# A change to a kernel

A Trainium2 kernel in raw Bass. Each change is traced through the code before it is run; then its result is given, and at the end why.

## The inputs

From the reference program:

~~~python
D_MODEL = 1024
BATCH = 1
SEQ = 512
DEPTH = 2
GRID_W = 64
CTX_LEN = 256
N_Q_HEADS = 8
N_KV_HEADS = 2
GROUP = N_Q_HEADS // N_KV_HEADS
HEAD_DIM = 64
ATTN_WIDTH = N_Q_HEADS * HEAD_DIM
KV_WIDTH = N_KV_HEADS * HEAD_DIM
CONV_WIDTH = D_MODEL - ATTN_WIDTH
IN_WIDTH = ATTN_WIDTH + 2 * KV_WIDTH + 2 * CONV_WIDTH
CONV_KERNEL = 31
CONV_PAD = CONV_KERNEL // 2
WINDOW = 128
BLOCK_Q = 128
SPAN = BLOCK_Q + 2 * WINDOW
D_FF = -(-8 * D_MODEL // (3 * 256)) * 256
ROPE_BASE = 10000.0
ROPE_HALF = HEAD_DIM // 2
ROPE_FREQS = HEAD_DIM // 4
EPS = 1e-6
NEG_INF = -1e30
SCALE = HEAD_DIM ** -0.5
kernel_name = "hybrid_swa_conformer_dit"
_drawn_inputs = setup_inputs
def setup_inputs(seed: int = 0) -> dict:
    key = jax.random.key(seed)
    ks = jax.random.split(key, 20)
    f32 = jnp.float32
    nrm = lambda k, shape, s: jax.random.normal(k, shape, f32) * s
    return {
        "x": nrm(ks[0], (BATCH, SEQ, D_MODEL), 1.0),
        "c": nrm(ks[1], (BATCH, D_MODEL), 1.0),
        "ctx": nrm(ks[2], (BATCH, CTX_LEN, D_MODEL), 1.0),
        "c_ctx": nrm(ks[3], (D_MODEL,), 1.0),
        "w_ada": nrm(ks[4], (DEPTH, D_MODEL, 6 * D_MODEL), D_MODEL ** -0.5),
        "b_ada": nrm(ks[5], (DEPTH, 6 * D_MODEL), 0.02),
        "g_mix": 1.0 + nrm(ks[6], (DEPTH, D_MODEL), 0.05),
        "w_in": nrm(ks[7], (DEPTH, D_MODEL, IN_WIDTH), D_MODEL ** -0.5),
        "attn_sink": nrm(ks[8], (DEPTH, N_Q_HEADS), 1.0),
        "w_dw": nrm(ks[9], (DEPTH, CONV_KERNEL, CONV_WIDTH), CONV_KERNEL ** -0.5),
        "b_dw": nrm(ks[10], (DEPTH, CONV_WIDTH), 0.02),
        "ln_g": 1.0 + nrm(ks[11], (DEPTH, CONV_WIDTH), 0.05),
        "ln_b": nrm(ks[12], (DEPTH, CONV_WIDTH), 0.02),
        "g_attn_out": 1.0 + nrm(ks[13], (DEPTH, ATTN_WIDTH), 0.05),
        "g_conv_out": 1.0 + nrm(ks[14], (DEPTH, CONV_WIDTH), 0.05),
        "w_out": nrm(ks[15], (DEPTH, D_MODEL, D_MODEL), D_MODEL ** -0.5),
        "g_ffn": 1.0 + nrm(ks[16], (DEPTH, D_MODEL), 0.05),
        "w_gate_up": nrm(ks[17], (DEPTH, D_MODEL, 2 * D_FF), D_MODEL ** -0.5),
        "w_down": nrm(ks[18], (DEPTH, D_FF, D_MODEL), D_FF ** -0.5),
        "g_final": 1.0 + nrm(ks[19], (D_MODEL,), 0.05),
    }
def setup_inputs(seed=0):
    import zlib
    import numpy as np
    out = dict(_drawn_inputs(seed))
    spreads = {}
    factors = {'attn_sink': 8.0, 'b_dw': 3.931, 'ln_b': 5.275}
    for name, (base, spread) in spreads.items():
        noise = np.random.default_rng([zlib.crc32(name.encode()), seed]).standard_normal(out[name].shape)
        drawn = base * np.exp(spread * noise) if base else spread * noise
        out[name] = __import__('jax').numpy.asarray(drawn.astype(out[name].dtype))
    for name, factor in factors.items():
        out[name] = (out[name] * factor).astype(out[name].dtype)
    return out
~~~

## The kernel

This version passes the check below. Parts that the changes do not touch are left out, as marked.

~~~python
import math
from contextlib import ExitStack
import numpy as np
import concourse.bass as bass
from concourse import mybir
F32, F32R, BF16 = mybir.dt.float32, mybir.dt.float32r, mybir.dt.bfloat16
ALU, ACT, AX = mybir.AluOpType, mybir.ActivationFunctionType, mybir.AxisListType
P = 128
D = 1024
DT = D // P
DEPTH = 2
N, L = 512, 256
T = N + L
TB, NB, LB = T // P, N // P, L // P
HEADS, KV, HD = 8, 2, 64
GRP = HEADS // KV
AW = HEADS * HD
CW = D - AW
CT = CW // P
TAPS = 31
PAD = TAPS // 2
HC = N + 2
HW = HC + L + 2
# ... lines 24 to 28 left out
SCALE = HD ** -0.5
MASKED = -1e30
MODS = 6
AG = 3
AGW = MODS * D // AG
CC = N + PAD
# ... lines 35 to 51 left out
FIRST, USES = {}, {}
# ... lines 53 to 74 left out
        self.engine, self.sem, self.n = engine, sem, 0
# ... lines 76 to 79 left out
def hybrid_backbone(nc, xT, params, w_ada, w_conv, w_mix, w_out, w_gu, w_dn0, w_dn1, w_dn2,
                    rope, ident_in, masks_in, out):
    with ExitStack() as ctx:
        def sb(name, shape, dt=F32):
            return ctx.enter_context(nc.sbuf_tensor(name, shape, dt))
        def sem(name):
            return ctx.enter_context(nc.semaphore(name))
# ... lines 87 to 96 left out
        ssum = sb("ssum", [P, T])
        sq = [sb(f"sq{j}", [P, T]) for j in range(2)]
        tmp = [sb(f"tmp{j}", [P, T]) for j in range(2)]
        act_out = sb("act_out", [P, T])
        rs = sb("inv_root", [P, T])
        shifted = sb("shift_product", [P, 2, 2])
# ... lines 103 to 107 left out
        mod = sb("mod", [P, DEPTH, MODS * DT, 2])
# ... lines 109 to 112 left out
        ident = sb("ident", [P, P])
        identb = sb("identb", [P, P], BF16)
        maskb = sb("maskb", [P, 2, P], BF16)
        mean_col = sb("mean_col", [P, 2])
        ones = sb("ones", [P, P])
# ... lines 118 to 123 stand in the diff
        psums = sb("psums", [P, 4])
        eps = sb("eps", [P, 1])
        sum_mark = sb("sum_mark", [P, 1])
        with ExitStack() as h_scope:
            hH = h_scope.enter_context(nc.sbuf_tensor("h_high", [P, DT, HW], F32R))
            hL = h_scope.enter_context(nc.sbuf_tensor("h_low", [P, DT, HW], F32R))
            with ExitStack() as s:
                z = s.enter_context(nc.sbuf_tensor("z_padded", [P, CT, ZW], F32))
                cv = s.enter_context(nc.sbuf_tensor("conv", [P, CT, T], F32))
                K2 = s.enter_context(nc.sbuf_tensor("k_stacked", [P, KV, 2, T], F32R))
                Q2 = s.enter_context(nc.sbuf_tensor("q_stacked", [P, HEADS, T], F32R))
            with ExitStack() as s:
                conv_high = s.enter_context(nc.sbuf_tensor("conv_high", [P, CT, ZW], F32R))
                conv_low = s.enter_context(nc.sbuf_tensor("conv_low", [P, CT, T], F32R))
                s.enter_context(nc.sbuf_tensor("gap_k_stacked", [P, KV * 2 * T], F32))
                attn_high = s.enter_context(nc.sbuf_tensor("attn_high", [P, CT, T], F32R))
                attn_low = s.enter_context(nc.sbuf_tensor("attn_low", [P, CT, T], F32R))
            with ExitStack() as s:
                s.enter_context(nc.sbuf_tensor("gap_z_conv", [P, CT * (ZW + T)], F32))
                s.enter_context(nc.sbuf_tensor("gap_k", [P, KV * 2 * T + HEADS * T - 2 * SH * RW], F32))
# ... lines 144 to 146 left out
            with ExitStack() as s:
                s.enter_context(nc.sbuf_tensor("gap_conv", [P, CT * (ZW + T)], F32))
                ada_in_u = s.enter_context(nc.sbuf_tensor("ada_in_u", [P, AGW], F32))
            with ExitStack() as s:
                s.enter_context(nc.sbuf_tensor("gap_ff", [P, 2 * max(CHUNKS) * T], F32))
# ... lines 152 to 155 left out
        with ExitStack() as s:
            prob = s.enter_context(nc.sbuf_tensor("prob", [P, 3, 5 * P], F32))
            V = s.enter_context(nc.sbuf_tensor("v_tokens", [P, TB, KV * HD], F32))
            s.enter_context(nc.sbuf_tensor("gap", [P, CT * HW - 5 * P * 3 - TB * KV * HD], F32))
            aT = s.enter_context(nc.sbuf_tensor("attn_out", [P, CT, T], F32))
            s.enter_context(nc.sbuf_tensor("gap2", [P, CT * (HW - T)], F32))
            PT = s.enter_context(nc.sbuf_tensor("probT", [P, 2, 5, GRP, P], F32))
        bank = ctx.enter_context(nc.psum_tensor("banks", [P, 8, 512], F32))
        wide = bank[:].rearrange("p b n -> p (b n)")
        ADA, SMALL, BC, PTB = 4, 5, 6, 4
        probs = [prob[:, 0, :], prob[:, 1, :], prob[:, 2, :], act_out[:, 0:5 * P]]
        def score_place(u, keys):
            at = 1024 * (u % 2) + (P if len(keys) == 5 else 0)
# ... lines 169 to 174 left out
        zr_in = [sem(f"z_shifted_in{j}") for j in range(2)]
        y_out = sem("out_stored")
        w_high, w_low = sem("w_high_ready"), sem("w_low_ready")
        gemm = sem("gemm_tile_done")
        slot_free = [sem(f"slot_read_out{j}") for j in range(2)]
        consts, cond_ok, casts_ok, nsink_ok = sem("constants_set"), sem("cond_ready"), sem("casts_ready"), sem("neg_sink_ready")
        ada_mm, ada_rowed = sem("ada_unit_done"), sem("ada_rows_copied")
        ada_read = sem("ada_tile_added")
        ada_tr, ada_cols = sem("ada_rows_transposed"), sem("ada_columns_ready")
        sum_ok, tok_mm, tok_root = sem("feature_sum_ready"), sem("token_mean_done"), sem("token_root_done")
        diag_ok, bc_ok = sem("diagonal_ready"), sem("stat_broadcast_done")
        sq_ok, sq_used = sem("square_ready"), sem("square_added")
        high_ok, h_ok, rs_ok = sem("h_high_ready"), sem("h_tile_ready"), sem("inv_root_ready")
        sh_high, sh_ok, sh_out = sem("shift_high_ready"), sem("shift_ready"), sem("gated_tile_ready")
# ... lines 189 to 195 stand in the diff
        pt_ps, pt_ok = sem("prob_transposed"), sem("probT_ready")
        pv_ok, a_ok = sem("pv_done"), sem("attn_group_ready")
        ln_d, ln_y, ln_s = sem("conv_centred"), sem("conv_scaled"), sem("conv_silu_done")
        conv_sum, conv_hi, conv_lo = sem("conv_sum_ready"), sem("conv_high_ready"), sem("conv_low_ready")
        an_ok = sem("attn_normalised")
        ff_high, ff_low = sem("ff_high_ready"), sem("ff_low_ready")
        y_ok = sem("out_tile_ready")
        dve_self, pool_self = sem("dve_self"), sem("pool_self")
        def col(name, i, layer=0):
            o = (layer * LAYER_COLS if name not in ("g_final", "cond") else 0) + OFF[name] + i
            return par[:, o:o + 1]
        def streams(context):
            return [(0, N, 0)] + ([(N, T, 1)] if context else [])
        def hcols(a, b):
            return slice(a, b) if a < N else slice(a + HC - N, b + HC - N)
        def mod_cols(context):
            return [(0, 0, N), (1, HC, HW)] if context else [(0, 0, N // 2), (1, N // 2, HC)]
# ... lines 213 to 222 left out
        STATS = [(l, s) for l in range(DEPTH) for s in ("n1", "mean", "var", "cn", "an", "n2")] + [(DEPTH, "n1")]
        sum_index = {s: i for i, s in enumerate([s for s in STATS if s[1] in ("n1", "an", "n2")])}
        conv_sum_index = {s: i for i, s in enumerate([s for s in STATS if s[1] in ("mean", "var", "cn")])}
        stat_index = {s: i for i, s in enumerate(STATS)}
# ... lines 227 to 239 left out
        group_index = {g: i for i, g in enumerate(groups)}
        ADA_IN = {(0, "u"): 1, (0, "qkv"): 2, (0, "gu0"): 3, (0, "gu1"): 4, (0, "dn1"): 5}
# ... lines 242 to 245 left out
        def gates_before(layer, where):
            return layer * (CT + FT) + (CT if where == "gu" else 0)
        def ada_units(layer, name, block):
# ... lines 249 to 256 stand in the diff
                place = k % 2
                uses[place] += 1
                second = {ADA_IN[0, "u"]: ada_in_u[:], ADA_IN[0, "qkv"]: ada_in_qkv}.get(g, ada_in_ff[:])
# ... lines 260 to 317 left out
        def _(pe):
# ... lines 319 to 334 left out
            def ada_turn(g):
                pe.wait_ge(ada_rowed, g + 1)
                for j in range(4):
                    last = nc.tensor.transpose(bank[:, SMALL, P * j:P * j + P], ada_row[g][:, P * j:P * j + P], ident[:])
                last.then_inc(ada_tr, 1)
# ... lines 340 to 344 left out
            def stat_tokens(key, blocks):
                sum_ready(key)
                width = mean_col[:, 0:1] if key[1] in ("n1", "n2") else mean_col[:, 1:2]
                for b in range(blocks):
                    last = mm(bank[:, SMALL, b:b + 1], ssum[:, P * b:P * b + P], width, start=True, stop=True)
                last.then_inc(tok_mm, 1)
            def stat_broadcast(key, blocks):
                if key[1] == "mean":
                    sum_ready(key)
                    pe.wait_ge(conv_ok, (CT - 1) * (key[0] + 1))
                    lat, con = ssum[:, 0:N], ssum[:, N:T]
                else:
                    pe.wait_ge(diag_ok, root_index[key] + 1)
                    if key[1] == "cn":
                        pe.wait_ge(a_ok, group_index[key[0], len(queries(key[0])) - 1] + 1)
                    if key[1] == "an":
                        pe.wait_ge(rs_ok, rs_index[key[0], "cn"] + 1)
                    lat, con = scratch[:, 0:N], scratch[:, N:T]
                last = mm(bank[:, BC, 0:N], ones[:], lat, start=True, stop=True)
                if blocks > NB:
                    last = mm(bank[:, BC + 1, 0:L], ones[:], con, start=True, stop=True)
                last.then_inc(bc_ok, 1)
# ... lines 367 to 380 left out
            def gemm_block(layer, name, i, j, ktiles, rhsH, rhsL, cols, ready=None, after=()):
                pe.wait_ge(w_low, i * 2 + (2 * FIRST[layer, name] + j + 1))
                if not isinstance(i, int) or USES[layer, name] + i > 0:
                    pe.wait_ge(slot_free[j], i + USES[layer, name])
                tile_product(j, 0, j, ktiles, rhsH, rhsL, 0, cols, ready, after)
# ... lines 386 to 446 left out
            def attention(layer, blocks):
                qs = queries(layer)
                order = [(q, i) for q in range(len(qs)) for i in range(GRP)]
                unit0 = GRP * group_index[layer, 0]
                def scores(n):
                    q, i = order[n]
# ... lines 453 to 462 stand in the diff
                    parts, at = [], first
                    for tiles in KEY_TILES[b]:
                        parts += [(at, P * len(tiles), Q2[:, g * GRP + i, P * b:P * b + P],
                                   key_columns(K2[:, g, part, :], tiles)) for part in range(2)]
                        at += P * len(tiles)
                    if b < NB:
                        place, m0, m1 = MASK_AT[b][0], *MASK_AT[b][1:]
                        parts.append((first + P * place, P * (m1 - m0), identb[:],
                                      maskb[:, m0:m1, :].rearrange("p m t -> p (m t)")))
                    in_bank = [at // 512 for at, *_ in parts]
                    for m, (at, w, lhs, rhs) in enumerate(parts):
                        last = mm(wide[:, at:at + w], lhs, rhs, start=in_bank[m] not in in_bank[:m],
                                  stop=in_bank[m] not in in_bank[m + 1:], skip_group_check=True)
                    last.then_inc(s_ok, 1)
                def turn(n):
# ... lines 478 to 486 left out
                    last.then_inc(pt_ps, 1)
                def values(q, m):
                    g, b, keys = qs[q]
                    n = group_index[layer, q]
                    if m == 0:
                        pe.wait_ge(pt_ok, GRP * (n + 1))
                        if q == 0:
                            pe.wait_ge(rs_ok, rs_index[layer, "var"] + 1)
                        if n >= 2:
                            pe.wait_ge(a_ok, n - 1)
                    for odd in range(2):
                        last = mm(bank[HD * odd:HD * odd + HD, BC + n % 2, 0:2 * P], V[:, keys[m], HD * g:HD * g + HD],
                                  PT[:, n % 2, m, 2 * odd:2 * odd + 2, :].rearrange("p h q -> p (h q)"),
# ... lines 500 to 515 stand in the diff
                        scores(n + 4)
                    if n >= GRP:
                        q = n // GRP - 1
                        for m in range(len(qs[q][2])):
# ... lines 520 to 532 left out
            for layer in range(DEPTH):
                context = layer == 0
                blocks = TB if context else NB
                pe.wait_ge(sh_ok, 2 * layer + 1)
                phase(layer, "u", DT, hH, hL, mod_cols(context), (h_ok, h_index[layer, "n1"]),
# ... lines 538 to 545 stand in the diff
                            ada_unit(u)
                        if ("qkv", 2 * i + j) in CONV_AFTER:
# ... lines 548 to 557 stand in the diff
                out_phase(layer, "oa", blocks)
                pe.wait_ge(sh_ok, 2 * layer + 2)
                for c, tiles in enumerate(CHUNKS):
                    phase(layer, f"gu{c}", DT, hH, hL, mod_cols(context), (h_ok, h_index[layer, "n2"]) if c == 0 else None,
# ... lines 562 to 566 left out
        def _(act):
            f = nc.scalar.activation
            def split_high(layer, name, i, j):
                step = 4 if name in ("oa", "ob") else 2
                done = 2 * USES[layer, name] + (2 * j + 2 if step == 4 else j + 1)
                act.wait_ge(gemm, i * step + done)
                act.wait_ge(raw_in[j], i * 16 + 16 * (FIRST[layer, name] + 2))
                k = ktiles_after(layer, name, i)
                f(wH[j][:, 0:k, :], raw[j][:, 0:k, :], ACT.Copy).then_inc(w_high, 1)
# ... lines 576 to 579 left out
            def square(series, layer, k, src):
                n = sq_index[layer, series] + k
                if n >= 2:
                    act.wait_ge(sq_used, n - 1)
                w = src.shape[-1]
                f(sq[n % 2][:, 0:w], src, ACT.Square).then_inc(sq_ok, 1)
            def root(key, blocks):
                act.wait_ge(tok_mm, root_index[key] + 1)
                f(per_tok[:, 0, 0:blocks], bank[:, SMALL, 0:blocks], ACT.Sqrt, bias=eps[:]).then_inc(tok_root, 1)
            def copy_root(key, width):
                act.wait_ge(bc_ok, stat_index[key] + 1)
                f(rs[:, 0:width], wide[:, 512 * BC:512 * BC + width], ACT.Copy).then_inc(rs_ok, 1)
# ... lines 592 to 599 left out
            def ada_rows(g):
# ... lines 601 to 603 left out
                f(ada_row[g], bank[:, ADA, :], ACT.Copy).then_inc(ada_rowed, 1)
            def ada_after(layer, name):
                if (layer, name) in ADA_IN and name in ON_PE:
                    ada_rows(ADA_IN[layer, name])
            def conv_copy(layer, k, width):
# ... lines 609 to 618 stand in the diff
                        f(cv[:, k, 0:width], z[:, k, 0:width], ACT.Silu, bias=col("ln_b", k, layer),
                          scale=col("ln_g", k, layer)).then_inc(ln_s, 1)
                elif n in (8, 9, 10, 11):
# ... lines 622 to 624 left out
                elif n in (12, 13, 14, 15):
                    k = n - 12
                    f(conv_high[:, k, 0:width], cv[:, k, 0:width], ACT.Copy, scale=col("g_conv", k, layer)).then_inc(conv_hi, 1)
            def attention(layer, width):
                qs = queries(layer)
                order = [(q, i) for q in range(len(qs)) for i in range(GRP)]
                unit0 = GRP * group_index[layer, 0]
                def exponential(n):
                    u, (q, i) = unit0 + n, order[n]
                    w, c = P * len(qs[q][2]), u % 4
                    act.wait_ge(max_ok, u + 1)
                    if u >= 4:
                        act.wait_ge(pt_ps, u - 3)
                    f(probs[u % 4][:, 0:w], score_place(u, qs[q][2]), ACT.Exp,
                      bias=nmax[:, c:c + 1], scale=SCALE, accum_out=psums[:, c:c + 1])
                    f(esink[:, c:c + 1], col("sink", qs[q][0] * GRP + i, layer), ACT.Exp,
                      bias=nmax[:, c:c + 1]).then_inc(exp_ok, 1)
                def prob_turned(n):
                    u, (q, i) = unit0 + n, order[n]
                    group = group_index[layer, q]
                    if n >= 2 * GRP:
                        act.wait_ge(pv_ok, group - 1)
                    w = len(qs[q][2])
# ... lines 648 to 660 stand in the diff
            act.wait_ge(consts, 5)
            f(cond[:, :, 0:2], par[:, OFF["cond"]:OFF["cond"] + 2 * DT].rearrange("p (k v) -> p k v", v=2),
              ACT.Silu).then_inc(cond_ok, 1)
# ... lines 664 to 669 left out
            f(maskb[:].rearrange("p m t -> p (m t)"), act_out[:, 0:2 * P], ACT.Copy).then_inc(casts_ok, 1)
# ... lines 671 to 679 left out
            for layer in range(DEPTH):
# ... lines 681 to 685 left out
                for i in range(PAIRS_OF["u"]):
# ... lines 687 to 690 left out
                    act.wait_ge(slot_free[1], USES[layer, "u"] + i + 1)
                    if CT * layer + i:
                        act.wait_ge(z_ok, CT * layer + i)
                    for a, b, v in streams(context):
                        last = f(act_out[:, a:b], tmp[1][:, a:b], ACT.Sigmoid, bias=shifted[:, 1, v:v + 1])
# ... lines 696 to 727 stand in the diff
                act.wait_ge(a_ok, group_index[layer, len(queries(layer)) - 1] + 1)
                for k in range(CT):
                    square("an", layer, k, aT[:, k, 0:width])
                copy_root((layer, "cn"), width)
                for t in range(DT):
# ... lines 733 to 736 left out
                    if t == 5:
                        for k in range(CT):
                            act.wait_ge(an_ok, CT * layer + k + 1)
                            f(attn_high[:, k, 0:width], aT[:, k, 0:width], ACT.Copy).then_inc(high_ok, 1)
# ... lines 741 to 799 left out
        def _(dve):
            chain = Chain(dve, dve_self)
            tt, stt, ts = nc.vector.tensor_tensor, nc.vector.scalar_tensor_tensor, nc.vector.tensor_scalar
            def f32(ap):
                return ap.bitcast(F32)
            def split_low(layer, name, i, j):
                dve.wait_ge(w_high, i * 2 + (2 * FIRST[layer, name] + j + 3))
                k = ktiles_after(layer, name, i)
                tt(wL[j][:, 0:k, :], raw[j][:, 0:k, :], f32(wH[j][:, 0:k, :]), ALU.subtract).then_inc(w_low, 1)
            def add_square(series, layer, k, width):
                n = sq_index[layer, series] + k
                dve.wait_ge(sq_ok, n + 1)
                if k:
                    dve.wait_ge(sq_used, n)
                    tt(ssum[:, 0:width], ssum[:, 0:width], sq[n % 2][:, 0:width], ALU.add).then_inc(sq_used, 1)
                else:
# ... lines 816 to 822 stand in the diff
                chain.link(nc.vector.reciprocal(per_tok[:, 1, 0:blocks], per_tok[:, 0, 0:blocks]))
                for b in range(blocks):
                    last = ts(diag[:, b, :], ident[:], per_tok[:, 1, b:b + 1], None, ALU.mult)
                last.then_inc(diag_ok, 1)
# ... lines 827 to 838 left out
            def scale_product(slot, context):
                src, like = product(slot, context)
                nc.vector.tensor_copy(shifted[:, slot, :], shift_cols(slot))
                tt(like(tmp[slot]), src, like(rs), ALU.mult).then_inc(slot_free[slot], 1)
            def ada_columns(g):
                layer, gg = g // AG, g % AG
# ... lines 845 to 851 left out
                if gg != 1:
                    which = gg // 2
                    vec = 1 if gg == 0 else 4
                    o = layer * LAYER_COLS + OFF["g_mix" if which == 0 else "g_ffn"]
                    for v in range(2):
# ... lines 857 to 863 stand in the diff
            def ada_multiply(unit):
                g, k = unit
# ... lines 866 to 878 left out
            def update(layer, slot, use, gate, t, context):
                dve.wait_ge(slot_free[slot], use)
# ... lines 881 to 884 left out
                last.then_inc(slot_free[slot], 1)
            def gate_out(layer, name, t, context):
                n = DT * layer + t
                dve.wait_ge(gemm, 2 * USES[layer, name] + t + 1)
                if n >= 2:
                    dve.wait_ge(x_added, n - 1)
                for a, b, v in streams(context):
# ... lines 892 to 901 stand in the diff
                    dve.wait_ge(s_ok, u + 1)
                    nc.vector.reduce_max(mx[:, c:c + 1], score_place(u, qs[q][2]), AX.X).then_inc(row_ok, 1)
                def neg_max(n):
                    u, (q, i) = unit0 + n, order[n]
# ... lines 906 to 909 left out
                def add_sink(n):
                    u, c = unit0 + n, (unit0 + n) % 4
                    dve.wait_ge(exp_ok, u + 1)
                    tt(psums[:, c:c + 1], psums[:, c:c + 1], esink[:, c:c + 1], ALU.add).then_inc(sink_ok, 1)
# ... lines 914 to 922 left out
                def group_out(q):
                    (g, b, _), n = qs[q], group_index[layer, q]
                    dve.wait_ge(pv_ok, n + 1)
                    nc.vector.tensor_copy(aT[:, 2 * g:2 * g + 2, P * b:P * b + P],
# ... lines 927 to 933 stand in the diff
                        row_max(n + 4)
                    if 0 <= n + 2 < len(order):
                        invert(n + 2)
                    if n + 4 < len(order):
# ... lines 938 to 943 stand in the diff
                        stt(out=conv_low[:, k, 0:width], in0=cv[:, k, 0:width], scalar=col("g_conv", k, layer),
                            in1=f32(conv_high[:, k, 0:width]), op0=ALU.mult, op1=ALU.subtract).then_inc(conv_lo, 1)
                    if n % GRP == 0 and n >= 2 * GRP:
# ... lines 947 to 960 stand in the diff
                if context:
                    ts(r[:, N:T], r[:, N:T], shifted[:, j, 1:2], None, ALU.add)
                stt(out=rot[:, 0:N], in0=rot[:, 0:N], scalar=shifted_rot[:, 0:1], in1=sinT[:], op0=ALU.add, op1=ALU.mult)
# ... lines 964 to 969 stand in the diff
                ts(nsink[:, layer, :], par[:, o:o + HEADS], -1.0, None, ALU.mult).then_inc(nsink_ok, 1)
            for k in range(DT):
# ... lines 972 to 976 left out
            for j in range(2):
                dve.wait_ge(w_high, j + 1)
                tt(wL[j][:], raw[j][:], f32(wH[j][:]), ALU.subtract).then_inc(w_low, 1)
# ... lines 980 to 983 left out
            for layer in range(DEPTH):
# ... lines 985 to 989 left out
                def taps(first, last):
                    if first == 0:
                        dve.wait_ge(zpad, layer + 1)
                    for j in range(first, last):
                        for a, b, v in streams(context):
                            at = (CC if v else 0) + j
# ... lines 996 to 1004 left out
                def u_pair(i):
# ... lines 1006 to 1011 left out
                    dve.wait_ge(gemm, 2 * use + 2)
                    scale_product(1, context)
                    split_low(layer, "u", i, 1)
                    dve.wait_ge(slot_free[0], use + 1)
                    dve.wait_ge(gate_ok, i + gates_before(layer, "u") + 1)
                    for a, b, v in streams(context):
                        at = PAD if a == 0 else CC + PAD
                        last = stt(out=z[:, i, at:at + b - a], in0=tmp[0][:, a:b], scalar=shifted[:, 0, v:v + 1],
                                   in1=act_out[:, a:b], op0=ALU.add, op1=ALU.mult)
                    last.then_inc(z_ok, 1)
                    dve.wait_ge(z_ok, CT * layer + i + 1)
                for i in range(PAIRS_OF["u"]):
# ... lines 1024 to 1064 stand in the diff
                    add_square("an", layer, k, width)
                sum_done("an", layer, CT)
                dve.wait_ge(rs_ok, rs_index[layer, "cn"] + 1)
                for t in range(DT):
# ... lines 1069 to 1073 left out
                    if t == 4:
                        dve.wait_ge(bc_ok, stat_index[layer, "an"] + 1)
                        for k in range(CT):
                            stt(out=aT[:, k, 0:width], in0=aT[:, k, 0:width], scalar=col("g_attn", k, layer),
                                in1=wide[:, 512 * BC:512 * BC + width], op0=ALU.mult, op1=ALU.mult).then_inc(an_ok, 1)
# ... lines 1079 to 1253 left out
    blocks = np.stack([np.concatenate([w[:, P * k:P * k + P, o:o + P] for k in ks], axis=2)
                       for o, ks in zip(outs, k_tiles)], axis=1)
# ... lines 1256 to 1265 left out
def host_constants():
# ... lines 1267 to 1274 left out
    rope = np.stack([np.cos(ang), sign * np.sin(ang)]).astype(np.float32)
    q, k = np.arange(P)[:, None], np.arange(P)[None, :]
    masks = np.concatenate([np.where(k >= q, 0.0, MASKED), np.where(k <= q, 0.0, MASKED)], axis=1).astype(np.float32)
    return rope, np.eye(P, dtype=np.float32), masks
def kernel(**inputs):
# ... lines 1280 to 1288 left out
        table.append(a["w_dw"][l][:, 0:P].T)
    table.append(cols(a["g_final"]))
# ... lines 1291 to 1297 stand in the diff
    w_out = np.ascontiguousarray(wo.transpose(0, 3, 1, 2, 4, 5).reshape(DEPTH, 2, 4, P, 2 * CT * P))
    gu = [o for i in range(FT) for o in (P * i, D_FF + P * i)]
# ... lines 1300 to 1305 left out
    rope, ident, masks = host_constants()
# ... lines 1307 to 1319 left out
~~~

## The check

Each version is built for the chip and then run in the instruction-level simulator with its race detector on. The run must end, and the outputs must be finite and agree with the reference within bounds. A version can fail by a data race, a semaphore race, a deadlock, NaN or inf, wrong values, a read of memory that it has not written, or a refusal by the build. The simulator fills memory that was never written with NaN and refuses most reads of bytes that still belong to an earlier tile. The race detector takes semaphore waits and drains, with what follows from them, as order. Queue order serves between TensorE's matmuls and transposes, except in the row-tile case below; on another engine it does not order a compute instruction's write after an earlier compute instruction's read, whatever the distance. It also counts as data races, when nothing orders them, two engines on one PSUM bank and 32-partition quadrant, reads included; two matmuls from different row tiles of one tiling mode into one bank and quadrant; and two Pool instructions in which different Q7 cores both read or both write the same 16 partitions, the cores being counted from each operand's start partition. A wait on an engine's compute instruction covers its earlier compute instructions. Most reads of SBUF or PSUM bytes last written under another tensor's name are refused, padding included.

## Change 1, to the kernel above

~~~diff
--- before.py
+++ after.py
@@ -118,6 +118,7 @@
         pick = sb("pick_stream", [P, 2, 32])
         per_tok = sb("per_tok", [P, 2, TB])
         mx = sb("row_max", [P, 4])
+        marks = sb("marks", [P, 2])
         nmax = sb("neg_max", [P, 4])
         nsink = sb("nsink", [P, DEPTH, HEADS])
         esink = sb("esink", [P, 4])
@@ -189,7 +190,8 @@
         x_added, gate_ok, z_ok, ff_ok = sem("x_tile_added"), sem("gate_ready"), sem("z_ready"), sem("ff_product_ready")
         conv_mm, conv_ok, zpad = sem("conv_sums_done"), sem("conv_tile_copied"), sem("z_padding_zero")
         conv0_ok = sem("conv_tile0_ready")
-        r_ok, qk_high, qk_ok = sem("rope_done"), sem("qk_high_ready"), sem("qk_ready")
+        r_ok, qk_high, q_ok = sem("rope_done"), sem("qk_high_ready"), sem("q_ready")
+        k_low, k_ok = sem("k_low_ready"), sem("k_ready")
         v_ok, v_tr, v_ready = sem("v_copied"), sem("v_transposed"), sem("v_ready")
         s_ok, max_ok, exp_ok, prob_ok = sem("scores_done"), sem("max_ready"), sem("exp_ready"), sem("prob_ready")
         row_ok, sink_ok, recip_ok = sem("row_max_ready"), sem("sink_added"), sem("inv_sum_ready")
@@ -249,8 +251,11 @@
             if (layer, name) not in ADA_IN:
                 return []
             blocks = 2 * PAIRS_OF[name]
-            at = (0, 1, 1, 2, 3, 3, 4, 5) if name == "qkv" else [blocks // DT * k for k in range(DT)]
+            at = (0, 1, 1, 2, 2, 3, 3, 4) if name == "qkv" else [blocks // DT * k for k in range(DT)]
             return [(ADA_IN[layer, name], k) for k in range(DT) if at[k] == block]
+        V_TILE, LAST_Q = 4, 5
+        ROPE_INDEX = {0: 0, 1: 1, 2: 2, 3: 3, LAST_Q: 4}
+        TURNED_BY_DVE = (8, 9)
         ADA_PLACES, uses, last_use = {}, [0, 0], [(ada_mm, DT), (ada_mm, DT)]
         for g in range(1, 2 * AG):
             for k in range(DT):
@@ -453,10 +458,13 @@
                     g, b, keys = qs[q]
                     u = unit0 + n
                     if n == 0:
-                        pe.wait_ge(qk_ok, 5 * (layer + 1))
+                        pe.wait_ge(k_ok, layer + 1)
+                        pe.wait_ge(q_ok, CT * layer + 2)
                         pe.wait_ge(conv_ok, (CT - 1) * (layer + 1))
-                        for j in range(2):
-                            pe.wait_ge(slot_free[j], USES[layer, "ob"])
+                    if n < 2:
+                        pe.wait_ge(slot_free[n], USES[layer, "ob"])
+                    if i == 0 and q == len(qs) // 2:
+                        pe.wait_ge(q_ok, CT * (layer + 1))
                     if u >= 2:
                         pe.wait_ge(exp_ok, u - 1)
                     first = 1024 * (u % 2) + (P if len(keys) == 5 else 0)
@@ -500,16 +508,21 @@
                                   start=(m == 0), stop=(m == len(keys) - 1), tile_position=(0, HD * odd))
                     if m == len(keys) - 1:
                         last.then_inc(pv_ok, 1)
-                scores(0)
+                turn_last = layer == 0
+                gemm_block(layer, "qkv", 2, 1, DT, hH, hL, mod_cols(blocks == TB),
+                           after=[(0, lambda: stat_tokens((layer, "var"), blocks)), (4, lambda: scores(0))])
+                if turn_last:
+                    ada_turn(ADA_IN[layer, "qkv"])
+                scores(1)
+                stat_broadcast((layer, "var"), blocks)
+                scores(2)
                 pe.wait_ge(v_ok, layer + 1)
                 pe.wait_ge(ada_cols, AG * (layer + 1))
                 for b in range(TB):
                     last = nc.tensor.transpose(wide[:, 512 * PTB + P * b:512 * PTB + P * b + P],
-                                               tmp[1][:, P * b:P * b + P], ident[:])
+                                               tmp[0][:, P * b:P * b + P], ident[:])
                 last.then_inc(v_tr, 1)
-                for n in range(1, 4):
-                    scores(n)
-                stat_broadcast((layer, "var"), blocks)
+                scores(3)
                 for n in range(len(order)):
                     turn(n)
                     if n + 4 < len(order):
@@ -538,8 +551,10 @@
                       (layer, "n1") if layer else None, TB)
                 for i in range(PAIRS_OF["qkv"]):
                     for j in range(2):
+                        if 2 * i + j == LAST_Q:
+                            break
                         turn = i + j == 0 and (layer, "qkv") in TURN_IN
-                        keys_or_values = 2 * i + j in (0, 5)
+                        keys_or_values = 2 * i + j in (0, V_TILE)
                         gemm_block(layer, "qkv", i, j, DT, hH, hL, mod_cols(context or keys_or_values),
                                    after=[(DT - 1, lambda: ada_turn(TURN_IN[layer, "qkv"]))] if turn else ())
                         for u in ada_units(layer, "qkv", 2 * i + j):
@@ -548,10 +563,6 @@
                             conv_tile(layer, CONV_AFTER["qkv", 2 * i + j])
                         if 2 * i + j == 1:
                             stat_broadcast((layer, "mean"), blocks)
-                        if 2 * i + j == 4:
-                            stat_tokens((layer, "var"), blocks)
-                if (layer, "qkv") in ADA_IN:
-                    ada_turn(ADA_IN[layer, "qkv"])
                 attention(layer, blocks)
                 stat_tokens((layer, "cn"), blocks)
                 out_phase(layer, "ob", blocks)
@@ -609,10 +620,16 @@
                 act.wait_ge(conv_mm, (CT - 1) * layer + k)
                 f(cv[:, k, 0:width], wide[:, 512 * BC:512 * BC + width], ACT.Identity, bias=col("b_dw", k, layer))\
                     .then_inc(conv_ok, 1)
+            def q_high(layer, t, width):
+                head, j = 2 * (ROPE_INDEX[t] - 1), t % 2
+                act.wait_ge(r_ok, 5 * layer + ROPE_INDEX[t] + 1)
+                f(Q2[0:HD, head, 0:width], tmp[j][0:HD, 0:width], ACT.Copy)
+                f(Q2[HD:P, head + 1, 0:width], tmp[j][HD:P, 0:width], ACT.Copy).then_inc(qk_high, 1)
             def conv_norm(layer, n, width):
-                if n == 0:
-                    act.wait_ge(slot_free[1], USES[layer, "ob"])
-                    copy_root((layer, "var"), width)
+                if n in (0, 1):
+                    split_high(layer, "qkv", 2, n)
+                elif n == 5:
+                    q_high(layer, LAST_Q, width)
                 elif n == 7:
                     for k in range(CT):
                         act.wait_ge(ln_y, CT * layer + k + 1)
@@ -648,13 +665,17 @@
                     act.wait_ge(pt_ps, u + 1)
                     f(PT[:, group % 2, 0:w, i % 2 * 2 + i // 2, :],
                       wide[:, 512 * PTB:512 * PTB + P * w].rearrange("p (k q) -> p k q", k=w), ACT.Copy).then_inc(pt_ok, 1)
-                act.wait_ge(v_tr, layer + 1)
-                f(V[:], wide[:, 512 * PTB:512 * PTB + T].rearrange("p (t c) -> p t c", t=TB), ACT.Copy).then_inc(v_ready, 1)
                 for n in range(-3, len(order)):
-                    if n >= 0:
+                    if n >= 0 and n not in TURNED_BY_DVE:
                         prob_turned(n)
                     if n + 3 < len(order):
                         exponential(n + 3)
+                    if n == -2:
+                        act.wait_ge(slot_free[1], USES[layer, "ob"])
+                        copy_root((layer, "var"), width)
+                        act.wait_ge(v_tr, layer + 1)
+                        f(V[:], wide[:, 512 * PTB:512 * PTB + T].rearrange("p (t c) -> p t c", t=TB), ACT.Copy)\
+                            .then_inc(v_ready, 1)
                     if n >= 0:
                         conv_norm(layer, n, width)
             act.wait_ge(par_in, 16)
@@ -696,32 +717,31 @@
                     last.then_inc(gate_ok, 1)
                 ada_after(layer, "u")
                 conv_copy(layer, 2, width)
-                for i in range(3):
-                    for j in range(2):
-                        split_high(layer, "qkv", i, j)
-                        t = 2 * i + j
-                        if 0 < t < 5:
-                            act.wait_ge(r_ok, 5 * layer + t + 1)
-                            f(Q2[0:HD, 2 * t - 2, 0:width], tmp[j][0:HD, 0:width], ACT.Copy)
-                            f(Q2[HD:P, 2 * t - 1, 0:width], tmp[j][HD:P, 0:width], ACT.Copy).then_inc(qk_high, 1)
-                        elif t == 0:
-                            act.wait_ge(r_ok, 5 * layer + t + 1)
-                            for g in range(KV):
-                                for half in range(2):
-                                    last = f(K2[HD * half:HD * half + HD, g, 0, :], tmp[0][HD * g:HD * g + HD, :], ACT.Copy)
-                            last.then_inc(qk_high, 1)
-                            conv_copy(layer, CT - 1, width)
-                        else:
-                            act.wait_ge(slot_free[1], USES[layer, "qkv"] + 3)
-                            for a, b, v in streams(True):
-                                last = f(tmp[1][:, a:b], tmp[1][:, a:b], ACT.Identity, bias=shifted[:, 1, v:v + 1])
-                            last.then_inc(v_ok, 1)
-                        if t == 2:
-                            for k in range(CT):
-                                act.wait_ge(ln_d, CT * layer + k + 1)
-                                square("var", layer, k, z[:, k, 0:width])
-                        if t == 4:
-                            root((layer, "var"), blocks)
+                for t in range(V_TILE):
+                    split_high(layer, "qkv", t // 2, t % 2)
+                    if t == 2:
+                        for k in range(CT):
+                            act.wait_ge(ln_d, CT * layer + k + 1)
+                            square("var", layer, k, z[:, k, 0:width])
+                    if t:
+                        q_high(layer, t, width)
+                    else:
+                        act.wait_ge(r_ok, 5 * layer + 1)
+                        for g in range(KV):
+                            for half in range(2):
+                                last = f(K2[HD * half:HD * half + HD, g, 0, :], tmp[0][HD * g:HD * g + HD, :], ACT.Copy)
+                        last.then_inc(qk_high, 1)
+                        conv_copy(layer, CT - 1, width)
+                        act.wait_ge(k_low, layer + 1)
+                        for g in range(KV):
+                            other = HD * (1 - g)
+                            last = f(K2[other:other + HD, g, 1, :], K2[HD * g:HD * g + HD, g, 1, :].bitcast(F32), ACT.Copy)
+                        last.then_inc(k_ok, 1)
+                act.wait_ge(slot_free[0], USES[layer, "qkv"] + 3)
+                for a, b, v in streams(True):
+                    last = f(tmp[0][:, a:b], tmp[0][:, a:b], ACT.Identity, bias=shifted[:, 0, v:v + 1])
+                last.then_inc(v_ok, 1)
+                root((layer, "var"), blocks)
                 ada_after(layer, "qkv")
                 attention(layer, width)
                 root((layer, "cn"), blocks)
@@ -816,7 +836,7 @@
                     nc.vector.tensor_copy(ssum[:, 0:width], sq[n % 2][:, 0:width]).then_inc(sq_used, 1)
             def sum_done(series, layer, tiles):
                 dve.wait_ge(sq_used, sq_index[layer, series] + tiles)
-                nc.vector.tensor_copy(mx[:, 0:1], ssum[:, 0:1]).then_inc(sum_ok, 1)
+                nc.vector.tensor_copy(marks[:, 0:1], ssum[:, 0:1]).then_inc(sum_ok, 1)
             def diagonal(key, blocks):
                 n = root_index[key] + 1
                 dve.wait_ge(tok_root, n)
@@ -857,7 +877,7 @@
                         last = stt(out=gain[:, layer, which, :, v], in0=mod[:, layer, vec * DT:(vec + 1) * DT, v],
                                    scalar=1.0, in1=par[:, o:o + DT], op0=ALU.add, op1=ALU.mult)
                     chain.link(last)
-                nc.vector.tensor_copy(mx[:, 1:2], mod[:, layer, 16 * gg, 0:1]).then_inc(ada_cols, 1)
+                nc.vector.tensor_copy(marks[:, 1:2], mod[:, layer, 16 * gg, 0:1]).then_inc(ada_cols, 1)
             def ada_after(layer, name):
                 if (layer, name) in ADA_IN:
                     ada_columns(ADA_IN[layer, name])
@@ -892,10 +912,18 @@
                     last = stt(out=tmp[t % 2][:, a:b], in0=bank[:, 2 * (t % 2) + (a >= N), 0:b - a],
                                scalar=mod[:, layer, 2 * DT + t, v:v + 1], in1=rs[:, a:b], op0=ALU.mult, op1=ALU.mult)
                 last.then_inc(slot_free[t % 2], 1)
-            def attention(layer, width):
+            def attention(layer, width, context):
                 qs = queries(layer)
                 order = [(q, i) for q in range(len(qs)) for i in range(GRP)]
                 unit0 = GRP * group_index[layer, 0]
+                def prob_turned(n):
+                    u, (q, i) = unit0 + n, order[n]
+                    group, w = group_index[layer, q], len(qs[q][2])
+                    dve.wait_ge(pv_ok, group - 1)
+                    dve.wait_ge(pt_ps, u + 1)
+                    nc.vector.tensor_copy(PT[:, group % 2, 0:w, i % 2 * 2 + i // 2, :],
+                                          wide[:, 512 * PTB:512 * PTB + P * w].rearrange("p (k q) -> p k q", k=w))\
+                        .then_inc(pt_ok, 1)
                 def row_max(n):
                     u, (q, _) = unit0 + n, order[n]
                     c = u % 4
@@ -927,7 +955,11 @@
                                           bank[:, BC + n % 2, 0:2 * P].rearrange("p (h q) -> p h q", h=2)).then_inc(a_ok, 1)
                 row_max(0)
                 neg_max(0)
+                rope_product(layer, LAST_Q, context)
+                ada_after(layer, "qkv")
                 for n in range(-3, len(order)):
+                    if n in TURNED_BY_DVE:
+                        prob_turned(n)
                     if 0 <= n + 2 < len(order):
                         add_sink(n + 2)
                     if n + 4 < len(order):
@@ -938,6 +970,13 @@
                         neg_max(n + 4)
                     if 0 <= n + 2 < len(order):
                         divide(n + 2)
+                    if n in (1, 2):
+                        split_low(layer, "qkv", 2, n - 1)
+                    if n == 3:
+                        dve.wait_ge(bc_ok, stat_index[layer, "var"] + 1)
+                        rope_turn(layer, LAST_Q, context)
+                    if n == 6:
+                        q_low(layer, LAST_Q, width)
                     if n in (16, 17, 18, 19):
                         k = n - 16
                         dve.wait_ge(conv_hi, CT * layer + k + 1)
@@ -947,14 +986,19 @@
                         group_out(n // GRP - 2)
                 group_out(len(qs) - 2)
                 group_out(len(qs) - 1)
-            def rope(layer, t, j, context, split):
+            def rope_product(layer, t, context):
+                dve.wait_ge(gemm, 2 * USES[layer, "qkv"] + t + 1)
+                if t == 2:
+                    dve.wait_ge(k_low, layer + 1)
+                elif t > 2:
+                    dve.wait_ge(q_ok, CT * layer + t - 2)
+                scale_product(t % 2, context)
+            def rope_turn(layer, t, context):
                 turned = [(m + FREQS) % 32 for m in range(32)]
+                j = t % 2
                 r, rot = tmp[j], scratch
-                dve.wait_ge(gemm, 2 * USES[layer, "qkv"] + t + 1)
                 if layer + t:
-                    dve.wait_ge(r_ok, 5 * layer + t)
-                scale_product(j, split)
-                split_low(layer, "qkv", t // 2, j)
+                    dve.wait_ge(r_ok, 5 * layer + ROPE_INDEX[t])
                 dve.wait_ge(slot_free[j], USES[layer, "qkv"] + t // 2 + 1)
                 nc.vector.stream_shuffle(shifted_rot[:], shifted[:, j, :], turned)
                 chain.link(nc.vector.stream_shuffle(rot[:, 0:N], r[:, 0:N], turned))
@@ -964,6 +1008,12 @@
                 chain.link(stt(out=r[:, 0:N], in0=r[:, 0:N], scalar=shifted[:, j, 0:1], in1=cosT[:], op0=ALU.add,
                                op1=ALU.mult))
                 tt(r[:, 0:N], r[:, 0:N], rot[:, 0:N], ALU.add).then_inc(r_ok, 1)
+            def q_low(layer, t, width):
+                head, j = 2 * (ROPE_INDEX[t] - 1), t % 2
+                dve.wait_ge(qk_high, 5 * layer + ROPE_INDEX[t] + 1)
+                tt(Q2[HD:P, head, 0:width], tmp[j][0:HD, 0:width], f32(Q2[0:HD, head, 0:width]), ALU.subtract)
+                tt(Q2[0:HD, head + 1, 0:width], tmp[j][HD:P, 0:width], f32(Q2[HD:P, head + 1, 0:width]),
+                   ALU.subtract).then_inc(q_ok, 1)
             dve.wait_ge(par_in, 16)
             for layer in range(DEPTH):
                 o = layer * LAYER_COLS + OFF["sink"]
@@ -1024,41 +1074,30 @@
                     u_pair(i)
                     if i:
                         taps(10 * i - 5, 10 * i + (i == 3))
-                for i in range(3):
-                    for j in range(2):
-                        t = 2 * i + j
-                        if 0 < t < 5:
-                            rope(layer, t, j, context, context)
-                            dve.wait_ge(qk_high, 5 * layer + t + 1)
-                            tt(Q2[HD:P, 2 * t - 2, 0:width], tmp[j][0:HD, 0:width], f32(Q2[0:HD, 2 * t - 2, 0:width]),
-                               ALU.subtract)
-                            tt(Q2[0:HD, 2 * t - 1, 0:width], tmp[j][HD:P, 0:width], f32(Q2[HD:P, 2 * t - 1, 0:width]),
-                               ALU.subtract).then_inc(qk_ok, 1)
-                        elif t == 0:
-                            rope(layer, t, j, True, True)
-                            dve.wait_ge(qk_high, 5 * layer + t + 1)
-                            for g in range(KV):
-                                for half in range(2):
-                                    last = tt(K2[HD * half:HD * half + HD, g, 1, :], tmp[0][HD * g:HD * g + HD, :],
-                                              f32(K2[HD * g:HD * g + HD, g, 0, :]), ALU.subtract)
-                            last.then_inc(qk_ok, 1)
-                        else:
-                            dve.wait_ge(gemm, 2 * USES[layer, "qkv"] + t + 1)
-                            dve.wait_ge(qk_ok, 5 * layer + 4)
-                            scale_product(1, True)
-                            split_low(layer, "qkv", i, j)
-                        if t == 1:
-                            ada_after(layer, "u")
-                            dve.wait_ge(bc_ok, stat_index[layer, "mean"] + 1)
-                            for k in range(CT):
-                                for a, b, _v in streams(context):
-                                    last = stt(out=z[:, k, a:b], in0=wide[:, 512 * BC + a:512 * BC + b], scalar=-1.0 / CW,
-                                               in1=cv[:, k, a:b], op0=ALU.mult, op1=ALU.add)
-                                last.then_inc(ln_d, 1)
-                        if t == 4:
-                            diagonal((layer, "var"), blocks)
-                ada_after(layer, "qkv")
-                attention(layer, width)
+                for t in range(V_TILE):
+                    rope_product(layer, t, context or t == 0)
+                    split_low(layer, "qkv", t // 2, t % 2)
+                    if t > 1:
+                        q_low(layer, t - 1, width)
+                    rope_turn(layer, t, context or t == 0)
+                    if t == 0:
+                        dve.wait_ge(qk_high, 5 * layer + 1)
+                        for g in range(KV):
+                            own = slice(HD * g, HD * g + HD)
+                            last = tt(K2[own, g, 1, :], tmp[0][own, :], f32(K2[own, g, 0, :]), ALU.subtract)
+                        last.then_inc(k_low, 1)
+                    if t == 1:
+                        ada_after(layer, "u")
+                        dve.wait_ge(bc_ok, stat_index[layer, "mean"] + 1)
+                        for k in range(CT):
+                            for a, b, _v in streams(context):
+                                last = stt(out=z[:, k, a:b], in0=wide[:, 512 * BC + a:512 * BC + b], scalar=-1.0 / CW,
+                                           in1=cv[:, k, a:b], op0=ALU.mult, op1=ALU.add)
+                            last.then_inc(ln_d, 1)
+                rope_product(layer, V_TILE, True)
+                q_low(layer, V_TILE - 1, width)
+                diagonal((layer, "var"), blocks)
+                attention(layer, width, context)
                 diagonal((layer, "cn"), blocks)
                 dve.wait_ge(tok_mm, root_index[layer, "cn"] + 1)
                 for k in range(CT):
@@ -1291,7 +1330,7 @@
     table.append(np.stack([cols(a["c"][0]), cols(a["c_ctx"])], axis=2).reshape(P, 2 * DT))
     tokens = np.concatenate([a["x"][0], a["ctx"][0]], axis=0)
     q_k_v, half = AW + 2 * KV * HD, AW + 2 * KV * HD + CW
-    mix = [o for i in range(CT) for o in (q_k_v + P * i, half + P * i)] + [P * i for i in (CT, *range(CT), CT + 1)]
+    mix = [o for i in range(CT) for o in (q_k_v + P * i, half + P * i)] + [P * i for i in (CT, 0, 1, 2, CT + 1, 3)]
     w_mix = weight_blocks(a["w_in"], mix, [range(DT)] * len(mix))
     wo = a["w_out"].reshape(DEPTH, 2, CT, P, DT // 2, 2, P)
     wo = wo.transpose(0, 1, 4, 3, 5, 2, 6).reshape(DEPTH, 2, 2, 2, P, 2 * CT * P)
~~~

### Trace

1. The hunks, in order.
- New SBUF `marks` [P,2].
- `qk_ok` becomes `q_ok`, `k_low`, `k_ok`.
- ada units of "qkv" end at block 4. New constants are `V_TILE=4`, `LAST_Q=5`, `ROPE_INDEX`, `TURNED_BY_DVE`.
- PE `scores`: waits split by unit (`k_ok`, `q_ok`, `slot_free[n]`).
- PE `attention`: block (2,1) runs inside, with `stat_tokens` after k 0 and `scores(0)` after k 4. V transposes read `tmp[0]`.
- PE main loop breaks at block 5.
- ACT: `q_high`; `conv_norm` 0/1 split weights, 5 does `q_high`; `copy_root` and V copy move to n=-2; units 8, 9 skipped; other-half K low copied here; V bias on `tmp[0]`, slot 0.
- DVE: marks in `marks`; `prob_turned` for 8, 9; `rope` cut into `rope_product`, `rope_turn`, `q_low`; LAST_Q work at n=-3, 3 and 6.
- Host: the w_mix order is K, Q0, Q1, Q2, V, Q3.

2. Do tile contents match heads? `(CT, 0, 1, 2, CT + 1, 3)` puts Q0..Q2 at t=1..3, V at 4 and Q3 at 5. `head = 2*(ROPE_INDEX[t]-1)` gives 0, 2, 4, 6, which agrees. `r_ok` and `qk_high` each count five a layer: K, then indices 1..4.

3. K low. DVE writes `K2[own, g, 1, :]` after `qk_high`, then raises `k_low`. ACT waits `k_low, layer + 1`, copies the other half and raises `k_ok`. Both halves of both groups are filled. The low values are already float32r, so the copy keeps them. The SBUF inputs of each subtract start in one quadrant.

4. tmp reuse on DVE, where queue order does not protect a write after a read.
- t=2 writes `tmp[0]` after `k_low`, which follows ACT's reads through `qk_high`.
- t=3 writes `tmp[1]` after `q_ok` 1, raised by `q_low(1)` in trip 2.
- t=4 writes `tmp[0]` after `q_ok` 2, raised in trip 3.
- t=5 writes `tmp[1]` after `q_ok` 3, raised after `rope_product(V_TILE)`.
Each increment is queued before its wait, so nothing hangs. V stays in `tmp[0]` while LAST_Q fills `tmp[1]`.

5. Does `exp(0)` overwrite h under the running product? `prob` reuses h_high. With HW=772, slot 0 covers floats 0..639, all in tile 0. `scores(0)` is queued after k 4, and `s_ok` covers earlier PE instructions, so tile 0 has been read if `tile_product` takes k outermost. Its body is left out, but the printed readiness pair and the `after` index by k suit that form. Slots 1 and 2, V, PT and aT are first written after results queued behind the whole product.

6. PSUM in the overlap. Block (2,1) accumulates in banks 2 and 3. `scores(0)` uses bank 0 or 1 and waits `slot_free[0] >= USES ob` = USES qkv+3, which is the V product. `stat_tokens` uses bank 5. `scores(1)` needs bank 2 and waits `slot_free[1]`, raised by `rope_product(LAST_Q)`. unit0 is a multiple of 4, so n and u have the same parity. Disjoint banks leave the open sums' written bits alone: the Trainium skill's PSUM page limits a first matmul's clear to its own bank and quadrants.

7. Bank 5 for V. ACT now raises `v_ok` before `root(var)` reads bank 5. Could the V transposes overwrite it? `stat_broadcast(var)` precedes them on PE and waits `diag_ok`, behind `tok_root`. In layer 0, `ada_turn` waits `ada_rowed`, raised after root on ACT; its reader is closed by `ada_cols`.

8. rs and scratch. `rope_product(5)` reads `rs` of n1; ACT's `copy_root(var)` waits `slot_free[1] >= USES ob`, so it comes after. `scratch` holds the var diagonal for PE; `rope_turn(5)` is preceded by `dve.wait_ge(bc_ok, stat_index[layer, "var"] + 1)`. The diagonal follows `rope_turn(3)` through `q_low(3)`'s wait on `qk_high`.

9. Start-up deadlock hunt. PE block (2,1) needs `w_low` from split (1,1) and `slot_free[1]` from t=3, both in DVE's trip 3. ACT root needs `tok_mm` from k 0. DVE's diagonal needs root and is queued before `row_max(0)`; PE `scores(0)` does not need the diagonal. DVE `rope_product(5)` needs the gemm, then `ada_after` needs `ada_turn`, queued before `scores(1)`. ACT n=-3 runs `exp(0)`; DVE n=-3 maxes unit 1; ACT n=-2 runs `exp(1)`, waits the broadcast, then waits `v_tr` behind `scores(2)`, which needs only `exp(0)`. `scores(3)` needs `exp(1)`. No cycle appears.

10. Weight splits. ACT (2,0) comes at the end of n=0 and DVE's at n=1; (2,1) at n=1 and n=2. Order in `w_high` and `w_low` is kept. The loading queue is left out; units at block 4 or earlier keep `ada_rows` ahead of attention, with PE's units queued before the moved block.

11. LAST_Q. `rope_turn` n=3, `q_high` n=5, `q_low` n=6. DVE n=6 waits ACT n=5, whose `exp(8)` needs `neg_max(8)` from DVE n=4. PE needs `q_ok` CT*(layer+1) first when queueing unit 24 (layer 0) or 16 (layer 1), at n=20 or 12. Group-major order of `queries` is left out; the halfway wait rests on it.

12. Units 8 and 9 on DVE. `prob_ok` 8 and 9 come from `divide` at n=6 and 7, so `turn` can run. `pv_ok >= group-1` protects the PT half. Is `pt_ok`, now raised by two engines, ambiguous? Banks 4 and 5 form the only transpose buffer, so a correct `turn(u)` must follow the copy of u-1; its waits are left out, but the buffer needs them. Then ACT's eighth, DVE's ninth and tenth and ACT's eleventh increments are serial. The DVE output is SBUF float32 and its input is one PSUM tensor, which is legal.

13. Marks. `ada_after` now follows `row_max(0)`; the old mark column 1 would have met `row_max(1)`. `marks` separates them, and later `sum_done` writes follow `sq_used` waits that cover the earlier mark. The growth is 8 bytes before padding.

14. Later reuse of `tmp[1]` by `gate_out` follows a gemm of "ob", which PE queued after its last `q_ok` wait, so `q_low` and `q_high` have ended. `shifted[:, 0]`, read by ACT, is covered by `v_ok` in the same way.

15. Weighing. No fault was found on the printed lines. The riskiest new access is `exp(0)` writing over h_high tile 0 during block (2,1), closed by `(4, lambda: scores(0))` with `s_ok`. Second is the shared `pt_ok`. The forecast is a pass, with the left-out `tile_product`, `turn` and loading queue as residual risk.

Verdict before the run: it passes the check (chance of passing: 77 in 100).

### Result

The version passed the check.

## Why change 1 passed

A near version failed with a data race:

~~~text
RaceCondition: Single-core race (core 0)
WRITE(row_max) without proper synchronization with prior op WRITE(row_max) which is DVE instruction #210, but this WRITE is only synchronized with DVE instructions through #209.
Prior Instruction I-8664 : DVE TensorCopy wait:S[dve_self]>=45 out=[dt.float32@row_max_set+1:[[4, 128], [1, 1]]] in=[dt.float32@mod_set+64:[[192, 128], [1, 1]]]  update:S[ada_columns_ready]++1
Current Instruction I-8666 : DVE TensorReduce wait:S[scores_done]>=2 out=[dt.float32@row_max_set+1:[[4, 128], [1, 1]]] in=[dt.float32@banks_set+1024:[[4096, 128], [1, 512]]] op=AluOpType.max axis=AxisListType.X  update:S[row_max_ready]++1
~~~

From that version to this one:

~~~diff
--- before.py
+++ after.py
@@ -119,4 +119,5 @@
         per_tok = sb("per_tok", [P, 2, TB])
         mx = sb("row_max", [P, 4])
+        marks = sb("marks", [P, 2])
         nmax = sb("neg_max", [P, 4])
         nsink = sb("nsink", [P, DEPTH, HEADS])
@@ -836,5 +837,5 @@
             def sum_done(series, layer, tiles):
                 dve.wait_ge(sq_used, sq_index[layer, series] + tiles)
-                nc.vector.tensor_copy(mx[:, 0:1], ssum[:, 0:1]).then_inc(sum_ok, 1)
+                nc.vector.tensor_copy(marks[:, 0:1], ssum[:, 0:1]).then_inc(sum_ok, 1)
             def diagonal(key, blocks):
                 n = root_index[key] + 1
@@ -877,5 +878,5 @@
                                    scalar=1.0, in1=par[:, o:o + DT], op0=ALU.add, op1=ALU.mult)
                     chain.link(last)
-                nc.vector.tensor_copy(mx[:, 1:2], mod[:, layer, 16 * gg, 0:1]).then_inc(ada_cols, 1)
+                nc.vector.tensor_copy(marks[:, 1:2], mod[:, layer, 16 * gg, 0:1]).then_inc(ada_cols, 1)
             def ada_after(layer, name):
                 if (layer, name) in ADA_IN:
~~~

The easiest place to break was the readiness mark beside the row maxima. This change moves `ada_after(layer, "qkv")` inside `attention`, after `neg_max(0)`, and the first loop trip (n = -3) then runs `row_max(1)`, which writes `mx[:, 1:2]`.

The near version still put the mark in that column. Its message names the pair: I-8664, the TensorCopy that raises `ada_columns_ready`, reading `mod_set+64` (layer 0, gg = 2), then I-8666, the reduction over `banks_set+1024`, which is unit 1. The reduction waits only for `scores_done` >= 2. On PE, `scores(1)` is now queued before `pe.wait_ge(ada_cols, AG * (layer + 1))`, so that semaphore does not imply the mark is complete, and the reduction was ordered only through DVE #209 while the mark is #210.

Before the change, `scores(1)` came after that PE wait, so `s_ok` carried the order. Writing the mark to `marks[:, 1:2]` removes the shared bytes.

The deciding rule is the message's: a later DVE write to the same bytes needs synchronization, and queue position does not give it. The near version's effect on a chip was not run.

The other moved accesses keep waits of their own: `q_ok` and `k_low` before `tmp` is rewritten, `slot_free[n]` before scores enter banks 0 to 3, and `bc_ok` before `scratch` is reused.

The trace in hindsight. The forecast was right. Step 13 decided it: the old mark column 1 meets `row_max(1)` and `marks` separates them, exactly the pair the near run reports. It did not name the moved PE order of `scores(1)` and the `ada_cols` wait. One detail of step 1 is off: `rope_product(layer, LAST_Q, context)` stands before the loop, not at n=-3; no later step depends on it. Steps 5, 11, 12 and part of 10 rested on the left-out `tile_product`, `queries`, `turn` and loading queue; the pass settles those doubts for the simulator only.

To carry over. When a helper call is moved past the first writes of a loop on the same engine, check every small scratch column it writes against those loop writes, and check whether another engine's wait on its semaphore, which used to supply the order, now comes later than the work it guarded.
